# A change to a kernel

A Trainium2 kernel in Tile for eight cores. Each change is traced through the code before it is run; then its result is given, and at the end why.

## The inputs

From the reference program:

~~~python
D_MODEL = 2048
BATCH = 1
SEQ = 256
DEPTH = 1
CHUNK = 64
EPS = 1e-6
NEG_INF = -1e30
GMLP_BLOCK = 128
GMLP_GROUPS = 8
GMLP_WIDTH = 1024
GMLP_GROUP_DIM = GMLP_WIDTH // GMLP_GROUPS
ATT_HEADS = 16
ATT_HEAD_DIM = 64
ATT_WIDTH = ATT_HEADS * ATT_HEAD_DIM
LEFT_CHUNKS = 8
BAND = LEFT_CHUNKS + 1
MAX_REL = 256
N_BRANCH = 2
IN_COLS = 2 * GMLP_WIDTH + 3 * ATT_WIDTH + N_BRANCH * D_MODEL
N_GROUPS = 4
EXPERTS_PER_GROUP = 8
TOP_K = 2
D_EXPERT = 512
N_MOD = 6
kernel_name = 'hybrid_gmlp_bandattn_hmoe_adaln'
_drawn_inputs = setup_float32
def setup_float32(seed: int = 0) -> dict:
    key = jax.random.key(0)
    ks = jax.random.split(key, 24)
    f32 = jnp.float32
    L, D = DEPTH, D_MODEL
    def nrm(k, shape, scale):
        return jax.random.normal(k, shape, f32) * scale
    return {
        'x': nrm(ks[0], (BATCH, SEQ, D), 1.0),
        'c': nrm(ks[1], (BATCH, D), 1.0),
        'ada_w': nrm(ks[2], (L, D, N_MOD * D), 0.5 * D ** -0.5),
        'ada_b': nrm(ks[3], (L, N_MOD * D), 0.02),
        'norm1_g': 1.0 + nrm(ks[4], (L, D), 0.1),
        'w_in': nrm(ks[5], (L, D, IN_COLS), D ** -0.5),
        'gmlp_ln_g': 1.0 + nrm(ks[6], (L, GMLP_WIDTH), 0.1),
        'gmlp_ln_b': nrm(ks[7], (L, GMLP_WIDTH), 0.02),
        'gmlp_w_s': nrm(ks[8], (L, GMLP_GROUPS, GMLP_BLOCK, GMLP_BLOCK), GMLP_BLOCK ** -0.5),
        'gmlp_b_s': 1.0 + nrm(ks[9], (L, GMLP_GROUPS, GMLP_BLOCK), 0.1),
        'rel_bias': nrm(ks[10], (L, ATT_HEADS, 2 * MAX_REL + 1), 0.5),
        'w_branch_a': nrm(ks[11], (L, GMLP_WIDTH, D), GMLP_WIDTH ** -0.5),
        'w_branch_b': nrm(ks[12], (L, ATT_WIDTH, D), ATT_WIDTH ** -0.5),
        'w_out': nrm(ks[13], (L, D, D), D ** -0.5),
        'norm2_g': 1.0 + nrm(ks[14], (L, D), 0.1),
        'w_group': nrm(ks[15], (L, D, N_GROUPS), D ** -0.5),
        'w_expert': nrm(ks[16], (L, N_GROUPS, D, EXPERTS_PER_GROUP), D ** -0.5),
        'w1': nrm(ks[17], (L, N_GROUPS, EXPERTS_PER_GROUP, D, D_EXPERT), D ** -0.5),
        'w3': nrm(ks[18], (L, N_GROUPS, EXPERTS_PER_GROUP, D, D_EXPERT), D ** -0.5),
        'w2': nrm(ks[19], (L, N_GROUPS, EXPERTS_PER_GROUP, D_EXPERT, D), D_EXPERT ** -0.5),
        'final_g': 1.0 + nrm(ks[20], (D,), 0.1),
    }
def setup_float32(seed=0):
    import zlib
    import numpy as np
    out = dict(_drawn_inputs(seed))
    spreads = {}
    factors = {'ada_b': 2.756,
     'gmlp_ln_g': 4.019,
     'gmlp_ln_b': 30.306,
     'gmlp_b_s': 4.245,
     'rel_bias': 3.328}
    for name, (base, spread) in spreads.items():
        noise = np.random.default_rng([zlib.crc32(name.encode()), seed]).standard_normal(out[name].shape)
        drawn = base * np.exp(spread * noise) if base else spread * noise
        out[name] = jnp.asarray(drawn.astype(out[name].dtype))
    for name, factor in factors.items():
        out[name] = (out[name] * factor).astype(out[name].dtype)
    return out
def setup_inputs():
    return {k: jnp.asarray(v).astype(jnp.bfloat16) for k, v in setup_float32(0).items()}
~~~

## The kernel

This version passes the check below. Parts that the changes do not touch are left out, as marked.

~~~python
import contextlib
import concourse.bass as bass
from concourse import mybir
from concourse.masks import make_identity
from concourse.replica_groups import CoreAddress, get_dma_mask_from_physical, logical_to_physical_core_id
G = [list(range(8))]
F32 = mybir.dt.float32
BF = mybir.dt.bfloat16
ALU = mybir.AluOpType
AF = mybir.ActivationFunctionType
AX = mybir.AxisListType
EPS = 1e-6
DEPTH = 3
BUFS = 24
CAP = 128
WIN = 80
NEG = -1e30
def input_shard_spec():
    ax = ("core_a", "core_b", "hbm")
    pair = ("core_a", "core_b")
    return {
        "x": (None, "hbm", None),
        "norm2_g": (None, ax),
        "gmlp_ln_g": (None, pair),
        "gmlp_ln_b": (None, pair),
# ... lines 26 to 38 left out
class Stream:
    def __init__(self, tc, pool, bufs):
        self.tc, self.nc, self.pool, self.bufs = tc, tc.nc, pool, bufs
        self.srcs, self.tiles, self.used, self.gone, self.dmas = [], [], 0, set(), []
    def load(self, dst, src, depth=DEPTH):
        d = self.nc.sync.dma_start(out=dst, in_=src)
        if len(self.dmas) >= depth:
            self.tc.add_manual_dep(d.ins, self.dmas[-depth].ins.name, mybir.DependencyInfo(mybir.DependencyClass.Sync, mybir.DependencyReason.DATA), reason="queue depth")
        self.dmas.append(d)
    def add(self, shape, src, cut=1):
        self.srcs.append((shape, src, cut))
        return len(self.srcs) - 1
    def pump(self):
        while len(self.tiles) < len(self.srcs) and len(self.tiles) < self.used + self.bufs:
            shape, src, cut = self.srcs[len(self.tiles)]
            t = self.pool.tile(shape, BF, name=f"w{len(self.tiles)}", tag="w")
            n = shape[1] // cut
            for i in range(cut):
                if len(shape) == 4 and i:
                    for k in (0, 2):
                        self.load(t[:, i, k:k + 2], src[:, i, k:k + 2], DEPTH + 2)
                elif len(shape) == 4:
                    self.load(t[:, i], src[:, i], DEPTH + 1)
                else:
                    sl = slice(i * n, (i + 1) * n)
                    self.load(t[:, sl], src[:, sl])
            self.tiles.append(t)
    def get(self, i):
        assert i < len(self.tiles), (i, len(self.tiles))
        return self.tiles[i]
    def done(self, i):
        self.gone.add(i)
        while self.used in self.gone:
            self.used += 1
        self.pump()
def kernel(tc, ins, outs):
    nc = tc.nc
    out = outs[0]
    pid = nc.sync.partition_id()
    pv = nc.vector.partition_id()
    V, A, P_, GP = nc.vector, nc.scalar, nc.tensor, nc.gpsimd
    ET = mybir.EngineType
    with contextlib.ExitStack() as st:
        wpool = st.enter_context(tc.tile_pool(name="w", bufs=BUFS))
        sb = st.enter_context(tc.tile_pool(name="sb", bufs=1))
        ps = st.enter_context(tc.tile_pool(name="ps", bufs=8, space=bass.MemoryType.PSUM))
        st.enter_context(tc.manual_schedule(engines={ET.SP, ET.PE, ET.DVE, ET.Activation}))
        def T(shape, dt=F32, name=None, bufs=1, tag=None):
            return sb.tile(shape, dt, name=name, tag=tag or name, bufs=bufs)
        def PS(shape, dt=F32, name="p"):
            return ps.tile(shape, dt, name=name, tag="ps")
        def xchg(dst, src, name, rearrange=None):
            with tc.collective(replica_groups=G, shared_outs=[dst], sems=1, stream=name) as cc:
                (recv,) = cc.sems
                kw = {"rearrange": "R p S f -> S p R f"} if rearrange else {"repeat": "R p f -> S p R f"}
                cc.remote_dma_broadcast_einops(dst, src, remote_sem=recv, **kw)
                cc.wait_inc(recv, 16, acquire=[dst])
        PIECES = [range(i, i + 2) for i in (2, 0, 4, 6)]
        def spread(dst, src, name):
            with tc.collective(replica_groups=G, shared_outs=[dst[:]], sems=4, stream=name) as cc:
                sems = cc.sems
                for arm in tc.SwitchCoreId([ET.Pool], n=128):
                    me = arm.logical % 8
                    phys = [logical_to_physical_core_id(arm.logical - me + i, arm.node_id_4) for i in range(8)]
                    for recv, slots in zip(sems, PIECES):
                        taken, moves = 0, []
                        for i in slots:
                            r = (me // 2 ^ (3, 2, 1, 0)[i // 2]) * 2 + i % 2
                            reach = get_dma_mask_from_physical(phys[me], phys[r]) & ~taken
                            n = 4 if slots[0] < 4 else 8
                            free = [e for e in range(16) if reach >> e & 1][:n]
                            assert len(free) == n
                            mask = sum(1 << e for e in free)
                            taken |= mask
                            a = CoreAddress.from_physical(phys[r])
                            moves.append(bass.RemoteDMATransfer(dma_engine_mask=mask, srcs=[src[:, i]],
                                                                dsts=[bass.Dst(dst[:, r ^ me], rid=a.rid, pnc=a.pnc, write_sem=recv.sem)]))
                        cc.remote_dma_fused(moves)
                for recv, q, n in zip(sems, (4, 6, 2, 0), (8, 8, 16, 16)):
                    cc.wait_inc(recv, n, acquire=[dst[:, q:q + 2]])
        def swap(dst, src, name):
            with tc.collective(replica_groups=G, shared_outs=[dst], sems=1, stream=name) as cc:
                (recv,) = cc.sems
                for arm in tc.SwitchCoreId([ET.Pool], n=128):
                    me = arm.logical % 8
                    here, there = (logical_to_physical_core_id(arm.logical - me + i, arm.node_id_4) for i in (me, me ^ 1))
                    a = CoreAddress.from_physical(there)
                    mask = get_dma_mask_from_physical(here, there)
                    assert mask == 0xffff
                    cc.remote_dma_fused([bass.RemoteDMATransfer(dma_engine_mask=mask, srcs=[src], dsts=[bass.Dst(dst, rid=a.rid, pnc=a.pnc, write_sem=recv.sem)])])
                cc.wait_inc(recv, 16, acquire=[dst])
        def blocks(p):
            b = p // 2
            b1 = p // 4 * 2 + (b + 1) % 2
            return [(b1 + 2) % 4, (b + 2) % 4, b1, b]
        ws = Stream(tc, wpool, BUFS)
        x, ada, win = ins["x"], ins["ada_w"], ins["w_in"]
        xt = T([128, 2, 2048], BF, "xt", tag="b8", bufs=3)
        ws.load(xt[:, 0, :], x[0])
        def adat(part):
            c = bass.ds(pid * 256 + part * 2048, 256)
            return [ws.add([128, 8, 256], ada[0, h * 1024:(h + 1) * 1024, c].rearrange("(k p) f -> p k f", p=128)) for h in range(2)]
        odd = pid % 2
        def wcol(base, step):
            c = bass.ds((pid // 2) * 256 + base + odd * step, 256)
            return [ws.add([128, 8, 256], win[0, h * 1024:(h + 1) * 1024, c].rearrange("(k p) f -> p k f", p=128)) for h in range(2)]
        adaA = [adat(i) for i in range(2)]
        wv, wq, wk = wcol(1024, 3072), wcol(0, 2048), wcol(3072, 0)
        wgt = [ws.add([128, 8, 256], win[0, h * 1024:(h + 1) * 1024, bass.ds(pid * 256 + b, 256)].rearrange("(k p) f -> p k f", p=128))
               for b in (5120, 7168) for h in range(2)]
        wa = ws.add([128, 8, 256], ins["w_branch_a"][0].rearrange("(k p) f -> p k f", p=128))
        wb = ws.add([128, 8, 256], ins["w_branch_b"][0].rearrange("(k p) f -> p k f", p=128))
        wo = [ws.add([128, 8, 256], ins["w_out"][0, h * 1024:(h + 1) * 1024, :].rearrange("(k p) f -> p k f", p=128)) for h in range(2)]
        adaB = [adat(i) for i in range(2, 5)]
        adaC = [adat(5)]
        W1, W3, W2 = {}, {}, {}
        pblk = blocks(pid)
        def expert(d, name, g):
            if name != "w2":
                d[g] = [ws.add([128, 4, 512], ins[name][0, g, 0, h * 512:(h + 1) * 512, :].rearrange("(k p) f -> p k f", p=128)) for h in range(4)]
            else:
                d[g] = []
                for j in range(4):
                    cols = ins[name][0, g, 0, :, bass.ds(pblk[j] * 512, 512)]
                    if g == 3 and j == 3:
                        d[g].append(ws.add([128, 2, 4, 256], cols.rearrange("(k p) (c f) -> p c k f", p=128, c=2), 2))
                    else:
                        d[g].append(ws.add([128, 4, 512], cols.rearrange("(k p) f -> p k f", p=128), 2 if g == 3 and j == 2 else 1))
        for g in range(4):
            expert(W1, "w1", g)
            if g:
                expert(W2, "w2", g - 1)
            expert(W3, "w3", g)
        expert(W2, "w2", 3)
        ws.pump()
        rows = T([116, 128], BF, "rows")
        crow = T([16, 128], BF, "crow")
        A.dma_start(out=crow[:], in_=ins["c"][0].rearrange("(n f) -> n f", f=128))
        A.dma_start(out=rows[0:96, :], in_=ins["ada_b"][0].rearrange("(n f) -> n f", f=128))
        A.dma_start(out=rows[96:112, :], in_=ins["norm1_g"][0].rearrange("(n f) -> n f", f=128))
        A.dma_start(out=rows[112:114, :], in_=ins["norm2_g"][0].rearrange("(n f) -> n f", f=128))
        idf = T([128, 128], F32, "idf")
        make_identity(nc, idf[:])
        mhalf = T([128, 2], F32, "mhalf")
        GP.memset(mhalf[:], -0.5)
        one1 = T([128, 1], F32, "one1")
        V.memset(one1[:], 1.0)
        epsc = T([128, 1], F32, "epsc")
        V.memset(epsc[:], EPS)
        wsrc = T([128, 512], BF, "wsrc")
        V.memset(wsrc[:], 0.0)
        onesb = T([128, 128], BF, "onesb")
        V.memset(onesb[:], 1.0)
        eights = T([128, 128], BF, "eights")
        V.memset(eights[:], 640.0 / WIN)
        fives = T([128, 128], BF, "fives")
        V.memset(fives[:], 640.0 / CAP)
        onesf = T([128, 128], F32, "onesf")
        V.memset(onesf[:], 1.0)
        aT = [T([128, 4, 128], BF, f"aT{g}") for g in range(4)]
        for t in aT:
            V.memset(t[:], 0.0)
        S4 = T([64, 2, 4, 128], BF, "S4", tag="t2")
        V.memset(S4[:], 0.0)
        GP.affine_select(out=S4[:], in_=S4[:], compare_op=ALU.not_equal, fill=1.0, base=0, pattern=[[-128, 2], [1, 4], [-1, 128]], channel_multiplier=4)
        idb = T([128, 128], BF, "idb")
        V.tensor_copy(idb[:], idf[:])
        dum = T([128, 1], F32, "dum")
        A.activation(dum[:], one1[:], AF.Gelu)
        def rsqrt(dst, src):
            GP.tensor_tensor(out=dst, in0=src, in1=mhalf[:], op=ALU.pow)
        def warm(n):
            p = PS([128, 512], F32, "warm")
            for _ in range(n):
                P_.matmul(p[:], lhsT=wsrc[:, 0:128], rhs=wsrc[:], start=True, stop=True)
        pcT = PS([128, 16], BF, "pcT")
        P_.transpose(pcT[:], crow[:], idb[0:16, 0:16])
        th = T([128, 16], F32, "th")
        A.activation(th[:], pcT[:], AF.Tanh, scale=0.5)
        ch = T([128, 16], F32, "ch")
        V.tensor_scalar(ch[:], pcT[:], 0.5, None, op0=ALU.mult)
        cs = T([128, 16], BF, "cs")
        V.scalar_tensor_tensor(cs[:], in0=th[:], scalar=1.0, in1=ch[:], op0=ALU.add, op1=ALU.mult)
        rp = PS([128, 116], BF, "rp")
        P_.transpose(rp[:], rows[:], idb[0:116, 0:116])
        vecs = T([128, 116], F32, "vecs")
        V.tensor_copy(vecs[:, 0:114], rp[:, 0:114])
        abo = T([128, 6, 1, 2], F32, "abo")
        V.tensor_copy(abo[:], vecs[:, 0:96].rearrange("p (a s t) -> p a s t", a=6, s=8)[:, :, bass.ds(pv, 1), :])
        swap(xt[:, 1, :], xt[:, 0, :], "x")
        ss = T([128, 3], F32, "ss")
        scr = T([128, 2048], BF, "scr", tag="b4", bufs=4)
        scr1 = T([128, 1024], BF, "scr1", tag="b4", bufs=4)
        scr2 = T([128, 256], BF, "scr2")
        rin = T([128, 2], F32, "rin")
        rstd1 = T([128, 2], F32, "rstd1")
        xn = T([128, 2, 2048], BF, "xn", tag="b8", bufs=3)
        xo = T([128, 2, 256], BF, "xo")
        A.activation(scr[:], xt[:, 0, :], AF.Square, accum_out=ss[:, 0:1])
        A.activation(scr[:, 0:1024], xt[:, 1, 0:1024], AF.Square, accum_out=ss[:, 1:2])
        for tt in range(2):
            place = bass.ds(1 - pv % 2 if tt else pv % 2, 1)
            if tt:
                V.scalar_tensor_tensor(scr1[:], in0=xt[:, 1, 1024:], scalar=1.0, in1=xt[:, 1, 1024:], op0=ALU.mult, op1=ALU.mult, accum_out=ss[:, 2:3])
                V.tensor_tensor(out=ss[:, 1:2], in0=ss[:, 1:2], in1=ss[:, 2:3], op=ALU.add)
            V.tensor_scalar(rin[:, tt:tt + 1], ss[:, tt:tt + 1], 1.0 / 2048, EPS, op0=ALU.mult, op1=ALU.add)
            GP.tensor_tensor(out=rstd1[:, tt:tt + 1], in0=rin[:, tt:tt + 1], in1=mhalf[:, 0:1], op=ALU.pow)
            V.tensor_scalar(xn[:, place, :], xt[:, tt:tt + 1, :], rstd1[:, tt:tt + 1], None, op0=ALU.mult)
            V.tensor_copy(xo[:, place, :], xt[:, tt:tt + 1, bass.ds(pv * 256, 256)])
        def modulate(p, tiles, i, h):
            w = ws.get(tiles[i][h])
            for dt in range(2):
                for k in range(8):
                    P_.matmul(p[:, i, dt:dt + 1], lhsT=w[:, k, dt * 128:(dt + 1) * 128], rhs=cs[:, h * 8 + k:h * 8 + k + 1],
                              start=i == h == dt == k == 0, stop=i == len(tiles) - 1 and h == dt == 1 and k == 7)
            ws.done(tiles[i][h])
        def own(p, m0, name):
            n = p.shape[1]
            m = T([128, 2 * n], F32, name)
            V.tensor_tensor(out=m[:].rearrange("p (a t) -> p a t", t=2), in0=p[:], in1=abo[:, m0:m0 + n, 0, :], op=ALU.add)
            return m
        psA = PS([128, 2, 2], F32, "psA")
        hT0 = T([128, 16, 256], BF, "hT0", tag="b8", bufs=3)
        def xposes(q):
            tp = PS([128, 4, 256], BF, "tp")
            for j in range(4):
                for tt in range(2):
                    k = q * 4 + j
                    P_.transpose(tp[:, j, tt * 128:(tt + 1) * 128], xn[:, tt, k * 128:(k + 1) * 128], idb[:])
            if q % 2:
                A.copy(hT0[:, q * 4:q * 4 + 4, :], tp[:])
            else:
                V.tensor_copy(hT0[:, q * 4:q * 4 + 4, :], tp[:])
        modulate(psA, adaA, 0, 0)
        modulate(psA, adaA, 0, 1)
        modulate(psA, adaA, 1, 0)
        modulate(psA, adaA, 1, 1)
        mAs = own(psA, 0, "mAs")
        mAr = T([128, 8, 4], F32, "mAr")
        xchg(mAr[:], mAs[:], "modA")
        for q in range(4):
            xposes(q)
        wsp = T([64, 2, 2, 128], BF, "wsp")
        GP.dma_start(out=wsp[:], in_=ins["gmlp_w_s"][0].rearrange("g (p e) s -> p g e s", e=2))
        brow = T([1, 4, 256], BF, "brow")
        for i, src in enumerate((ins["gmlp_ln_g"][:, :], ins["gmlp_ln_b"][:, :], ins["gmlp_b_s"][0].rearrange("g t -> (g t)").unsqueeze(0), ins["final_g"][:].unsqueeze(0))):
            GP.dma_start(out=brow[:, i, :], in_=src)
        H = T([128, 4, 256], BF, "H", tag="s1")
        H32 = T([32, 4, 352], BF, "H32", tag="s5")
        rb = ins["rel_bias"][0, 0:4, :]
        GP.dma_start(out=H32[:], in_=bass.AP(rb.tensor, rb.offset + 129, [[1, 32], [513, 4], [1, 352]]))
        alt = T([128, 2, 8], F32, "alt")
        GP.memset(alt[:], 0.0)
        GP.memset(alt[:, 0, 0:8:2], 1.0)
        GP.memset(alt[:, 1, 1:8:2], 1.0)
        bitc = T([128, 6, 8], F32, "bitc")
        GP.memset(bitc[:], 0.0)
        for b in range(3):
            for i, v in ((b, 1.0), (3 + b, -1.0)):
                GP.memset(bitc[:, i, :].rearrange("p (h c l) -> p h c l", c=2, l=1 << b)[:, :, 1], v)
        J = T([128, 128], BF, "J")
        GP.memset(J[:], 0.0)
        GP.affine_select(out=J[:], in_=J[:], compare_op=ALU.not_equal, fill=1.0, base=-127, pattern=[[1, 128]], channel_multiplier=1)
        U = T([128, 128], BF, "U")
        GP.memset(U[:], 1.0)
        GP.affine_select(out=U[:], in_=U[:], compare_op=ALU.is_gt, fill=0.0, base=0, pattern=[[1, 128]], channel_multiplier=-1)
        iot = T([128, 128], BF, "iot")
        GP.iota(iot[:], pattern=[[1, 128]], base=1, channel_multiplier=0, allow_small_or_imprecise_dtypes=True)
        ball = T([128, 4, 256], BF, "ball")
        for i in range(2):
            p = PS([128, 512], F32, "pbr")
            P_.matmul(p[:], lhsT=onesb[0:1, :], rhs=brow[:, 2 * i:2 * i + 2, :], start=True, stop=True)
            A.copy(ball[:, 2 * i:2 * i + 2, :], p[:].rearrange("p (a b) -> p a b", a=2))
        lng, lnb, fgb = ball[:, 0, :], ball[:, 1, :], ball[:, 3, :]
        bsb = ball[:, 2, :].rearrange("p (g t) -> p g t", g=2)
        for i in range(2):
            p = PS([128, 2, 256], F32, "pH")
            for b in range(4):
                P_.matmul(p[32 * b:32 * b + 32], lhsT=idb[0:32, 0:32], rhs=H32[:, 2 * i:2 * i + 2, 32 * b:32 * b + 256], start=True, stop=True, tile_position=(0, 32 * b))
            A.copy(H[:, 2 * i:2 * i + 2, :], p[:])
        warm(5)
        mA = T([128, 32], F32, "mA")
        V.tensor_copy(mA[:].rearrange("p (a r t) -> p r a t", a=2, r=8), mAr[:].rearrange("p r (a t) -> p r a t", a=2))
        A1 = T([128, 16], F32, "A1")
        V.scalar_tensor_tensor(A1[:], in0=mA[:, 16:32], scalar=1.0, in1=vecs[:, 96:112], op0=ALU.add, op1=ALU.mult)
        hT = T([128, 16, 256], BF, "hT", tag="b8", bufs=3)
        for k in range(16):
            if k % 4 == 3:
                A.activation(hT[:, k, :], hT0[:, k, :], AF.Identity, bias=mA[:, k:k + 1], scale=A1[:, k:k + 1])
            else:
                V.tensor_scalar(hT[:, k, :], hT0[:, k, :], A1[:, k:k + 1], mA[:, k:k + 1], op0=ALU.mult, op1=ALU.add)
        role = T([128, 2, 1], F32, "role")
        V.tensor_copy(role[:], alt[:, :, bass.ds(pv, 1)])
        isg, isa = role[:, 0], role[:, 1]
        bits = T([128, 6, 1], F32, "bits")
        V.tensor_copy(bits[:], bitc[:, :, bass.ds(pv, 1)])
        vblk = blocks(pv)
        def tokmajor(w, tt):
            p = PS([128, 256], F32, "ptm")
            for k in range(16):
                P_.matmul(p[:], lhsT=hT[:, k, tt * 128:(tt + 1) * 128], rhs=ws.get(w[k // 8])[:, k % 8, :], start=k == 0, stop=k == 15)
            return p
        def chmajor(w, hf):
            p = PS([128, 256], F32, "pcm")
            for k in range(16):
                P_.matmul(p[:], lhsT=ws.get(w[k // 8])[:, k % 8, hf * 128:(hf + 1) * 128], rhs=hT[:, k, :], start=k == 0, stop=k == 15)
            return p
        def gone(w):
            for i in w:
                ws.done(i)
        vg = T([128, 2, 256], F32, "vg", tag="s2")
        vb = T([128, 2, 256], BF, "vb")
        lst = T([128, 2, 2], F32, "lst")
        for tt in range(2):
            p = tokmajor(wv, tt)
            A.activation(vg[:, tt, :], p[:], AF.Gelu, accum_out=lst[:, tt, 0:1])
# ... lines 355 to 376 left out
        QS = ((0, slice(0, 128)), (1, slice(128, 384)))
        def scores(h):
            hs = slice(h % 2 * 64, h % 2 * 64 + 64)
            sc = PS([128, 384], F32, "sc")
            for i, (q, kk, off) in enumerate(((0, 0, 0), (1, 0, 1), (1, 1, 0))):
                reg = sc[:, i * 128:(i + 1) * 128]
                P_.matmul(reg, lhsT=H[:, h, off * 128:(off + 1) * 128], rhs=J[:], start=True, stop=False)
                P_.matmul(reg, lhsT=qT[hs, h // 2, q * 128:(q + 1) * 128], rhs=kT[hs, h // 2, kk * 128:(kk + 1) * 128], start=False, stop=True)
            for qt, sl in QS:
                V.tensor_reduce(out=nmx[:, h, qt:qt + 1], in_=sc[:, sl], axis=AX.X, op=ALU.max, negate=True)
            for qt, sl in QS:
                A.activation(pex[:, h, sl], sc[:, sl], AF.Exp, bias=nmx[:, h, qt:qt + 1], accum_out=sme[:, h, qt:qt + 1])
        def probs(h):
            V.reciprocal(sme[:, h, :], sme[:, h, :])
            for qt, sl in QS:
                V.tensor_scalar(prb[:, h, sl], pex[:, h, sl], sme[:, h, qt:qt + 1], None, op0=ALU.mult)
        def turn(h):
            tpp = PS([128, 3, 128], BF, "tpp")
            for i in range(3):
                P_.transpose(tpp[:, i, :], prb[:, h, i * 128:(i + 1) * 128], idb[:])
            A.copy(pT[:, h], tpp[:])
        def gate(gi, dt):
            p = PS([128, 256], F32, "pg")
            for k in range(16):
                P_.matmul(p[:], lhsT=ws.get(wgt[gi * 2 + k // 8])[:, k % 8, dt * 128:(dt + 1) * 128], rhs=hT[:, k, :], start=k == 0, stop=k == 15)
            return p
        def values(hf):
            p = PS([128, 256], F32, "py")
            for h in (2 * hf, 2 * hf + 1):
                hs = slice(h % 2 * 64, h % 2 * 64 + 64)
                vs = slice(h * 64, h * 64 + 64)
                P_.matmul(p[hs, 0:128], lhsT=vb[:, 0, vs], rhs=pT[:, h, 0, :], start=True, stop=True)
                P_.matmul(p[hs, 128:256], lhsT=vb[:, 0, vs], rhs=pT[:, h, 1, :], start=True, stop=False)
                P_.matmul(p[hs, 128:256], lhsT=vb[:, 1, vs], rhs=pT[:, h, 2, :], start=False, stop=True)
            return p
        p = chmajor(wk, 0)
# ... lines 413 to 418 left out
        V.tensor_reduce(out=ls[:].rearrange("p a b -> p (a b)"), in_=lsr[:].rearrange("p r f -> p f r"), axis=AX.X, op=ALU.add)
        V.tensor_scalar(ls[:], ls[:], 1.0 / 1024, None, op0=ALU.mult)
        mu2 = T([128, 2], F32, "mu2")
        V.tensor_tensor(out=mu2[:], in0=ls[:, :, 0], in1=ls[:, :, 0], op=ALU.mult)
# ... lines 423 to 436 left out
        V.tensor_scalar(vg[:, 1, :], vg[:, 1, :], ls[:, 1, 0:1], rstdl[:, 1:2], op0=ALU.subtract, op1=ALU.mult)
        GP.tensor_tensor(out=vg[:, 1, :], in0=vg[:, 1, :], in1=lng, op=ALU.mult)
        GP.tensor_tensor(out=vn[:, 1, :], in0=vg[:, 1, :], in1=lnb, op=ALU.add)
        V.scalar_tensor_tensor(vg[:, 0, :], in0=vg[:, 0, :], scalar=ls[:, 0, 0:1], in1=lng, op0=ALU.subtract, op1=ALU.mult)
        V.scalar_tensor_tensor(vn[:, 0, :], in0=vg[:, 0, :], scalar=rstdl[:, 0:1], in1=lnb, op0=ALU.mult, op1=ALU.add)
        WT = T([128, 2, 128], BF, "WT")
        wtp = PS([128, 2, 2, 64], BF, "wtp")
        for g in range(2):
            for e in range(2):
                P_.transpose(wtp[:, g, e, :], wsp[:, g, e, :], idb[0:64, 0:64])
        V.tensor_copy(WT[:].rearrange("p g (t e) -> p g e t", e=2), wtp[:])
        V.memset(WT[64:128, :, 0:64], 0.0)
# ... lines 449 to 457 left out
        for g in range(2):
            pm = PS([128, 2, 128], F32, "pm")
            for nb in range(2):
                P_.matmul(pm[:, nb, :], lhsT=vn[:, nb, g * 128:(g + 1) * 128], rhs=WT[:, g, :], start=True, stop=True)
            V.tensor_tensor(out=yt[:, g, :].rearrange("p (a b) -> p a b", a=2), in0=pm[:], in1=bsb[:, g:g + 1, :].to_broadcast([128, 2, 128]), op=ALU.add)
        yr = []
# ... lines 464 to 471 left out
        Wg = T([64, 4, 4], BF, "Wg")
        GP.dma_start(out=Wg[:], in_=ins["w_group"][0].rearrange("(p e) f -> p e f", e=4))
        We = T([64, 4, 4, 8], BF, "We")
        for g in range(4):
            GP.dma_start(out=We[:, g], in_=ins["w_expert"][0, g].rearrange("(p e) f -> p e f", e=4))
        for dt in range(2):
            p = gate(1, dt)
# ... lines 479 to 489 left out
        def branch(w, which, dt):
            p = PS([128, 256], F32, "pb")
            for i in range(8):
                hf, j = i // 4, i % 4
                k = j * 2 + hf
                P_.matmul(p[:], lhsT=w[:, k, dt * 128:(dt + 1) * 128], rhs=yr[hf][:, j * 2 + which, :], start=i == 0, stop=i == 7)
            return p
# ... lines 497 to 502 left out
        ws.done(wb)
        for dt in range(2):
            p = branch(ws.get(wa), 0, dt)
            V.scalar_tensor_tensor(t2[:, dt, :], in0=tg[:, dt, :], scalar=1.0, in1=p[:], op0=ALU.add, op1=ALU.mult)
            V.tensor_tensor(out=pre[:, dt * 256:(dt + 1) * 256], in0=t1[:, dt, :], in1=t2[:, dt, :], op=ALU.add)
        ws.done(wa)
        prer = T([128, 8, 512], BF, "prer", tag="b8", bufs=3)
        xchg(prer[:], pre[:], "pre")
        xoT = T([128, 2, 256], F32, "xoT")
        pxo = PS([128, 2, 256], BF, "pxo")
        for dt in range(2):
            for tt in range(2):
                P_.transpose(pxo[:, dt, tt * 128:(tt + 1) * 128], xo[:, tt, dt * 128:(dt + 1) * 128], idb[:])
        V.tensor_copy(xoT[:], pxo[:])
        psB = PS([128, 3, 2], F32, "psB")
        for i in range(3):
            for h in range(2):
                modulate(psB, adaB, i, h)
        mB = own(psB, 2, "mB")
        def wout(dt):
            p = PS([128, 256], F32, "po")
            for k in range(16):
                P_.matmul(p[:], lhsT=ws.get(wo[k // 8])[:, k % 8, dt * 128:(dt + 1) * 128],
                          rhs=prer[:, k // 2, (k % 2) * 256:(k % 2) * 256 + 256], start=k == 0, stop=k == 15)
            return p
        po = [wout(dt) for dt in range(2)]
        ws.done(wo[0])
        ws.done(wo[1])
        g1h = T([128, 2], F32, "g1h")
        V.tensor_scalar(g1h[:], mB[:, 0:2], 0.5, None, op0=ALU.mult)
        A2 = T([128, 2], F32, "A2")
        V.scalar_tensor_tensor(A2[:], in0=mB[:, 4:6], scalar=1.0, in1=vecs[:, 112:114], op0=ALU.add, op1=ALU.mult)
        WrA = T([128, 2, 36], BF, "WrA")
        for dt in range(2):
            V.tensor_scalar(WrA[:, dt, :], Wr[:, dt, :], A2[:, dt:dt + 1], None, op0=ALU.mult)
        lgs = T([128, 75], F32, "lgs")
        x2T = T([128, 2, 256], F32, "x2T", tag="s4")
        x2b = T([128, 2, 256], BF, "x2b")
        sq = T([128, 2, 256], BF, "sq", tag="vb")
        for dt in range(2):
            V.scalar_tensor_tensor(x2T[:, dt, :], in0=po[dt][:], scalar=g1h[:, dt:dt + 1], in1=xoT[:, dt, :], op0=ALU.mult, op1=ALU.add)
            A.copy(x2b[:, dt, :], x2T[:, dt, :])
            V.tensor_tensor(out=sq[:, dt, :], in0=x2T[:, dt, :], in1=x2T[:, dt, :], op=ALU.mult)
        s2b = T([128, 2], BF, "s2b")
        V.tensor_copy(s2b[:], mB[:, 2:4])
        pc = PS([36, 1], F32, "pc")
        for dt in range(2):
            P_.matmul(pc[:], lhsT=Wr[:, dt, :], rhs=s2b[:, dt:dt + 1], start=dt == 0, stop=dt == 1)
        V.memset(lgs[:, 74:75], 0.0)
        V.tensor_copy(lgs[0:36, 74:75], pc[:])
        pl = PS([128, 2, 37], F32, "pl")
        for tt in range(2):
            for dt in range(2):
                P_.matmul(pl[:, tt, 0:36], lhsT=x2b[:, dt, tt * 128:(tt + 1) * 128], rhs=WrA[:, dt, :], start=dt == 0, stop=dt == 1)
            for dt in range(2):
                P_.matmul(pl[:, tt, 36:37], lhsT=sq[:, dt, tt * 128:(tt + 1) * 128], rhs=onesb[:, 0:1], start=dt == 0, stop=dt == 1)
        V.tensor_copy(lgs[:, 0:74], pl[:].rearrange("p a b -> p (a b)"))
        lgr = T([128, 8, 75], F32, "lgr", tag="s5")
        xchg(lgr[:], lgs[:], "lg")
        px2 = PS([128, 2, 256], F32, "px2")
        for tt in range(2):
            for dt in range(2):
                P_.transpose(px2[:, tt, dt * 128:(dt + 1) * 128], x2T[:, dt, tt * 128:(tt + 1) * 128], idf[:])
        x2 = T([128, 2, 256], F32, "x2")
        A.copy(x2[:], px2[:])
# ... lines 568 to 576 left out
        V.tensor_reduce(out=lg[:], in_=lgr[:].rearrange("p r f -> p f r"), axis=AX.X, op=ALU.add)
# ... lines 578 to 582 left out
        cdg = T([36, 36], F32, "cdg")
        V.tensor_scalar(cdg[:], idf[0:36, 0:36], lg[0:36, 74:75], None, op0=ALU.mult)
        pC36 = PS([128, 36], F32, "pC36")
        P_.matmul(pC36[:], lhsT=onesf[0:36, :], rhs=cdg[:], start=True, stop=True)
        warm(8)
        L = T([128, 2, 36], F32, "L")
# ... lines 589 to 593 left out
        V.tensor_reduce(out=gmx[:], in_=L[:, :, 0:4], axis=AX.X, op=ALU.max)
        pen = T([128, 2, 4], F32, "pen")
        V.tensor_tensor(out=pen[:], in0=L[:, :, 0:4], in1=gmx[:].to_broadcast([128, 2, 4]), op=ALU.is_ge)
        V.tensor_scalar(pen[:], pen[:], 1.0, 1e30, op0=ALU.subtract, op1=ALU.mult)
        em = T([128, 2, 4, 8], F32, "em")
        V.tensor_tensor(out=em[:], in0=L[:, :, 4:36].rearrange("p t (g e) -> p t g e", g=4), in1=pen[:].unsqueeze(3).to_broadcast([128, 2, 4, 8]), op=ALU.add)
# ... lines 600 to 604 left out
        V.tensor_tensor(out=sel[:], in0=emf, in1=top[:, :, 1:2].to_broadcast([128, 2, 32]), op=ALU.is_ge)
        sel4 = sel[:].rearrange("p t (g e) -> p t g e", g=4)
        pp = PS([128, 2, 4, 8], F32, "pp")
        for tt in range(2):
# ... lines 609 to 611 left out
            for tj in range(2):
                for g in range(3):
                    mms.append((pp[:, tt, g + 1:4, :], onesb, sel4[:, tj, g:g + 1, :].to_broadcast([128, 3 - g, 8])))
            for i, (o, l, r) in enumerate(mms):
                P_.matmul(o, lhsT=l[:], rhs=r, start=i == 0, stop=i == len(mms) - 1)
        pn = PS([128, 40], F32, "pn")
        for i, (o, l, r) in enumerate([(pn[:, 0:32], eights, sel[:, tt, :]) for tt in range(2)]
                                      + [(pn[:, 32:40], fives, sel4[:, tt, g]) for tt in range(2) for g in range(4)]):
            P_.matmul(o, lhsT=l[:], rhs=r, start=i == 0, stop=i == 9)
# ... lines 621 to 624 left out
        V.tensor_reduce(out=posm[:].rearrange("p (t e) -> p t e", t=2), in_=pos4[:].rearrange("p t g e -> p t e g"), axis=AX.X, op=ALU.max)
# ... lines 626 to 634 left out
        for hf in range(2):
            for dt in range(2):
# ... lines 637 to 640 left out
                if dt:
                    A.activation(xd[:, hf * 4:hf * 4 + 4, dt, :], p[:], AF.Identity, bias=mB[:, 2 + dt:3 + dt], scale=A2[:, dt:dt + 1])
                else:
                    V.tensor_scalar(xd[:, hf * 4:hf * 4 + 4, dt, :], p[:], A2[:, dt:dt + 1], mB[:, 2 + dt:3 + dt], op0=ALU.mult, op1=ALU.add)
        warm(13)
        XT = T([128, 8, 256], BF, "XT", tag="b4", bufs=4)
        xchg(XT[:], xd[:].rearrange("p s a b -> p s (a b)"), "xd", True)
        def gate2():
            mC = T([128, 16], F32, "mC", bufs=2)
            V.tensor_copy(mC[:], mCr[:].rearrange("p r f -> p (r f)"))
            return mC
        def combine(name):
            E = T([128, 2, 36], F32, "E" + name)
# ... lines 654 to 665 left out
            cmf = T([128, 2, 4, 1], F32, "cmf" + name)
            V.tensor_copy(cmf[:], cmb[:].rearrange("p t (g e) -> p t g e", g=4)[:, :, :, bass.ds(pv, 1)])
            return cmf
        def spill():
            room = [T([128, 2, 2048], BF, f"room{i}", tag="b8", bufs=3) for i in range(3)]
            def W(i, n):
                return room[i // 2][:, i % 2, :].rearrange("p (a b) -> p a b", a=n)
            wi = 0
            mC = gate2()
            g2o = T([128, 2], F32, "g2o")
            V.tensor_copy(g2o[:], mC[:, bass.ds(pv * 2, 2)])
            g2 = T([128, 256], F32, "g2b")
            p = PS([128, 256], F32, "pg2")
            for dt in range(2):
                dg = T([128, 128], F32, "dg")
                V.tensor_scalar(dg[:], idf[:], g2o[:, dt:dt + 1], None, op0=ALU.mult)
                P_.matmul(p[:, dt * 128:(dt + 1) * 128], lhsT=onesf[:], rhs=dg[:], start=True, stop=True)
            V.tensor_copy(g2[:], p[:])
            cmo = T([128, 2, 4], BF, "cmo")
# ... lines 685 to 689 left out
            for half in range(2):
                GP.iota(io2[:], pattern=[[1, 128]], base=half * CAP + 1, channel_multiplier=0, allow_small_or_imprecise_dtypes=True)
                Pm2 = W(0, 16).rearrange("p (t r) f -> p t r f", t=2)
                for tt in range(2):
# ... lines 694 to 696 left out
                for hf in range(2):
                    for dt in range(2):
                        p = PS([128, 4, 128], F32, "pd2")
                        for tt in range(2):
                            P_.matmul(p[:].rearrange("p a b -> p (a b)"), lhsT=xs[:, tt, dt * 128:(dt + 1) * 128],
                                      rhs=Pm2[:, tt, hf * 4:hf * 4 + 4, :].rearrange("p a b -> p (a b)"), start=tt == 0, stop=tt == 1)
                        V.tensor_scalar(xd2[:, hf * 4:hf * 4 + 4, dt, :], p[:], A2[:, dt:dt + 1], mB[:, 2 + dt:3 + dt], op0=ALU.mult, op1=ALU.add)
                XT2 = W(2, 8)
                xchg(XT2, xd2.rearrange("p s a b -> p s (a b)"), f"xd2{half}", True)
                V.tensor_copy(Po2[:], Pm2[:, :, bass.ds(pv, 1), :])
                pcw2 = PS([128, 4], F32, "pcw2")
                for tt in range(2):
# ... lines 709 to 711 left out
                for q in range(2):
                    tp2 = PS([128, 4, 2, 128], BF, "tp3")
                    for r in range(4):
                        for tt in range(2):
                            P_.transpose(tp2[:, r, tt, :], Pm2[:, tt, q * 4 + r, :], idb[:])
                    V.tensor_copy(PT2[:, q * 4:q * 4 + 4], tp2[:])
                Y2 = [PS([128, 512], F32, f"Z{n}") for n in range(4)]
                for g in range(4):
                    pu2 = []
                    for w in ("w1", "w3"):
                        p = PS([128, 512], F32, "up2")
                        for h in range(4):
                            t = W(4 + wi % 2, 4)
                            wi += 1
                            GP.dma_start(out=t, in_=ins[w][0, g, 0, h * 512:(h + 1) * 512, :].rearrange("(k p) f -> p k f", p=128))
                            for j in range(4):
                                k = h * 4 + j
# ... lines 729 to 735 left out
                    for j in range(4):
                        P_.transpose(tpa[:, j, :], act2[:, j * 128:(j + 1) * 128], idb[:])
                    aT2 = prb[:].rearrange("p a b -> p (a b)")[:, 0:512].rearrange("p (k f) -> p k f", k=4)
                    V.tensor_copy(aT2, tpa[:])
                    for k in range(4):
                        t = W(4 + wi % 2, 1)[:, 0, :]
                        wi += 1
                        GP.dma_start(out=t, in_=ins["w2"][0, g, 0, k * 128:(k + 1) * 128, :])
                        for n in range(4):
                            P_.matmul(Y2[n][:], lhsT=aT2[:, k, :], rhs=t[:, n * 512:(n + 1) * 512], start=g == 0 and k == 0, stop=g == 3 and k == 3)
# ... lines 746 to 748 left out
                yrv2 = W(2, 8)
                xchg(yrv2, ysd2, f"y2{half}", True)
                for tt in range(2):
                    pz2 = PS([128, 256], F32, "pz2")
# ... lines 753 to 757 left out
        owned = T([128, 4], F32, "owned")
        V.tensor_scalar(owned[:].unsqueeze(2), pn[:, 0:32].rearrange("p (g e) -> p g e", g=4)[:, :, bass.ds(pv, 1)], WIN / 640.0, None, op0=ALU.mult)
        keep = T([128, 1], F32, "keep")
        V.memset(keep[:], 1.0)
# ... lines 762 to 774 left out
        Po = T([128, 2, 1, 128], BF, "Po")
        V.tensor_copy(Po[:], Pm[:, :, bass.ds(pv, 1), :])
        PoC = T([128, 2, 4, 128], BF, "PoC", tag="s1")
        for tt in range(2):
# ... lines 779 to 792 left out
        def slotweights():
            pcw = PS([128, 4, 128], F32, "pcw")
            for tt in range(2):
                P_.matmul(pcw[:], lhsT=onesb[:], rhs=PoC[:, tt], start=tt == 0, stop=tt == 1)
            cwB = T([128, 4, 128], F32, "cwB", tag="s2")
            V.tensor_copy(cwB[:], pcw[:])
            return cwB
        YC = ((0, 512), (512, 512), (1024, 512), (1536, 256), (1792, 256))
        Y = [PS([128, n], F32, f"Y{c}") for c, n in YC]
        for g in range(4):
            first = nc.values_load(nums[0:1, g - 1:g], engines=(ET.PE, ET.DVE), min_val=0, max_val=CAP - WIN) if g else 0
            win = bass.ds(first, WIN)
            def up(wt, name):
                p = PS([128, 4, WIN], F32, name)
                for k in range(16):
                    for f in range(4):
                        P_.matmul(p[:, f, :], lhsT=ws.get(wt[k // 4])[:, k % 4, f * 128:(f + 1) * 128],
                                  rhs=XT[:, k // 2, bass.ds(first + (k % 2) * 128, WIN)], start=k == 0 and f == 0, stop=k == 15 and f == 3)
                    if k % 4 == 3:
                        ws.done(wt[k // 4])
                return p
# ... lines 814 to 816 left out
            if g == 0:
                cwB = slotweights()
                PT = T([128, 8, 2, 128], BF, "PT", tag="b4", bufs=4)
                for q in range(2):
                    tp2 = PS([128, 4, 2, 128], BF, "tp2")
                    for r in range(4):
                        for tt in range(2):
                            P_.transpose(tp2[:, r, tt, :], Pq[:, tt, q * 4 + r, :], idb[:])
                    V.tensor_copy(PT[:, q * 4:q * 4 + 4], tp2[:])
            V.tensor_tensor(out=sa[:], in0=sa[:], in1=cwB[:, g:g + 1, win].to_broadcast([128, 4, WIN]), op=ALU.mult)
# ... lines 827 to 834 left out
            if g == 1:
                mC = gate2()
                g2f = T([128, 2048], BF, "g2f")
                mCb = T([128, 16], BF, "mCb")
                for j, b in enumerate(vblk):
                    V.tensor_copy(mCb[:, 4 * j:4 * j + 4], mC[:, bass.ds(b * 4, 4)])
                for n in range(4):
                    p = PS([128, 512], F32, "pg2")
                    for i in range(4):
                        P_.matmul(p[:, i * 128:(i + 1) * 128], lhsT=mCb[:, n * 4 + i:n * 4 + i + 1].to_broadcast([128, 128]), rhs=idb[:], start=True, stop=True)
                    A.copy(g2f[:, n * 512:(n + 1) * 512], p[:])
                x2h = [T([128, 2, 256], BF, f"x2h{i}", tag=("yy", "vn")[i]) for i in range(2)]
# ... lines 847 to 853 left out
        PZ = [PS([128, 256], F32, "pz") for tt in range(2)]
        for i, (y, (c, n)) in enumerate(zip(Y, YC)):
            if i == 0:
                for tt in range(2):
                    for j, h in enumerate(x2h):
                        P_.matmul(PZ[tt][:], lhsT=idb[:], rhs=h[:, tt, :], start=j == 0, stop=False)
            w = ws.get(W2[3][min(i, 3)])
            for k in range(4):
# ... lines 862 to 874 left out
        HALF = (slice(0, 128), slice(128, 256))
        with tc.collective(replica_groups=G, shared_outs=[finr[:], fsr[:]], sems=5, stream="fin") as cc:
            sems = cc.sems
            def send(dst, src, sem):
                cc.remote_dma_broadcast_einops(dst, src, remote_sem=sem, repeat="R p f -> S p R f")
# ... lines 880 to 898 left out
        def norm(tt):
            V.tensor_reduce(out=sf[:, tt, 0:1], in_=fsr[:, tt].rearrange("p r f -> p f r"), axis=AX.X, op=ALU.add)
            A.activation(sf[:, tt, 1:2], sf[:, tt, 0:1], AF.Sqrt, scale=1.0 / 2048, bias=epsc[:])
        norm(0)
        for tt in range(2):
            V.reciprocal(sf[:, tt, 1:2], sf[:, tt, 1:2])
            A.activation(ot[:, tt, 7:8], finr[:, tt, 7:8], AF.Copy, scale=sf[:, tt, 1:2])
            for c0, c1, c2, eng in ((0, 4, 4, nc.sync), (4, 7, 8, A)) if tt else ((0, 2, 2, nc.sync), (2, 4, 4, nc.sync), (4, 7, 8, A)):
                V.tensor_scalar(ot[:, tt, c0:c1], finr[:, tt, c0:c1], sf[:, tt, 1:2], None, op0=ALU.mult)
                eng.dma_start(out=out[0, tt * 128:tt * 128 + 128, c0 * 256:c2 * 256], in_=ot[:, tt, c0:c2].rearrange("p r f -> p (r f)"))
# ... lines 909 to 911 left out
~~~

## The check

Each version is built for the chip and then run in the instruction-level simulator with its race detector on. The run must end, and the outputs must be finite and agree with the reference within bounds. A version can fail by a data race, a semaphore race, a deadlock, NaN or inf, wrong values, a read of memory that it has not written, or a refusal by the build. The simulator fills memory that was never written with NaN and refuses most reads of bytes that still belong to an earlier tile. Tile gives a tile its slot at its first write; tiles of one tag take their slots in the order in which the code first writes them, while other ready work may be reordered; a deadlock over slots is found when the kernel is built.

## Change 1, to the kernel above

~~~diff
--- before.py
+++ after.py
@@ -135,6 +135,9 @@
         x, ada, win = ins["x"], ins["ada_w"], ins["w_in"]
         xt = T([128, 2, 2048], BF, "xt", tag="b8", bufs=3)
         ws.load(xt[:, 0, :], x[0])
+        rows = T([30, 128], BF, "rows")
+        for t in range(2):
+            nc.sync.dma_start(out=rows[t * 6:t * 6 + 6, :], in_=ins["ada_b"][0].rearrange("(a n) -> a n", a=6)[:, bass.ds(pid * 256 + t * 128, 128)])
         def adat(part):
             c = bass.ds(pid * 256 + part * 2048, 256)
             return [ws.add([128, 8, 256], ada[0, h * 1024:(h + 1) * 1024, c].rearrange("(k p) f -> p k f", p=128)) for h in range(2)]
@@ -171,12 +174,10 @@
             expert(W3, "w3", g)
         expert(W2, "w2", 3)
         ws.pump()
-        rows = T([116, 128], BF, "rows")
         crow = T([16, 128], BF, "crow")
         A.dma_start(out=crow[:], in_=ins["c"][0].rearrange("(n f) -> n f", f=128))
-        A.dma_start(out=rows[0:96, :], in_=ins["ada_b"][0].rearrange("(n f) -> n f", f=128))
-        A.dma_start(out=rows[96:112, :], in_=ins["norm1_g"][0].rearrange("(n f) -> n f", f=128))
-        A.dma_start(out=rows[112:114, :], in_=ins["norm2_g"][0].rearrange("(n f) -> n f", f=128))
+        A.dma_start(out=rows[12:28, :], in_=ins["norm1_g"][0].rearrange("(n f) -> n f", f=128))
+        A.dma_start(out=rows[28:30, :], in_=ins["norm2_g"][0].rearrange("(n f) -> n f", f=128))
         idf = T([128, 128], F32, "idf")
         make_identity(nc, idf[:])
         mhalf = T([128, 2], F32, "mhalf")
@@ -203,6 +204,9 @@
         GP.affine_select(out=S4[:], in_=S4[:], compare_op=ALU.not_equal, fill=1.0, base=0, pattern=[[-128, 2], [1, 4], [-1, 128]], channel_multiplier=4)
         idb = T([128, 128], BF, "idb")
         V.tensor_copy(idb[:], idf[:])
+        upper = T([16, 32], BF, "upper")
+        V.memset(upper[:], 0.0)
+        V.tensor_copy(upper[:, 16:32], idf[0:16, 0:16])
         dum = T([128, 1], F32, "dum")
         A.activation(dum[:], one1[:], AF.Gelu)
         def rsqrt(dst, src):
@@ -219,12 +223,11 @@
         V.tensor_scalar(ch[:], pcT[:], 0.5, None, op0=ALU.mult)
         cs = T([128, 16], BF, "cs")
         V.scalar_tensor_tensor(cs[:], in0=th[:], scalar=1.0, in1=ch[:], op0=ALU.add, op1=ALU.mult)
-        rp = PS([128, 116], BF, "rp")
-        P_.transpose(rp[:], rows[:], idb[0:116, 0:116])
-        vecs = T([128, 116], F32, "vecs")
-        V.tensor_copy(vecs[:, 0:114], rp[:, 0:114])
-        abo = T([128, 6, 1, 2], F32, "abo")
-        V.tensor_copy(abo[:], vecs[:, 0:96].rearrange("p (a s t) -> p a s t", a=6, s=8)[:, :, bass.ds(pv, 1), :])
+        rp = PS([128, 30], BF, "rp")
+        P_.transpose(rp[:], rows[:], idb[0:30, 0:30])
+        vecs = T([128, 30], F32, "vecs")
+        V.tensor_copy(vecs[:], rp[:])
+        abo = vecs[:, 0:12].rearrange("p (t a) -> p a t", t=2)
         swap(xt[:, 1, :], xt[:, 0, :], "x")
         ss = T([128, 3], F32, "ss")
         scr = T([128, 2048], BF, "scr", tag="b4", bufs=4)
@@ -255,7 +258,7 @@
         def own(p, m0, name):
             n = p.shape[1]
             m = T([128, 2 * n], F32, name)
-            V.tensor_tensor(out=m[:].rearrange("p (a t) -> p a t", t=2), in0=p[:], in1=abo[:, m0:m0 + n, 0, :], op=ALU.add)
+            V.tensor_tensor(out=m[:].rearrange("p (a t) -> p a t", t=2), in0=p[:], in1=abo[:, m0:m0 + n, :], op=ALU.add)
             return m
         psA = PS([128, 2, 2], F32, "psA")
         hT0 = T([128, 16, 256], BF, "hT0", tag="b8", bufs=3)
@@ -284,9 +287,9 @@
         for i, src in enumerate((ins["gmlp_ln_g"][:, :], ins["gmlp_ln_b"][:, :], ins["gmlp_b_s"][0].rearrange("g t -> (g t)").unsqueeze(0), ins["final_g"][:].unsqueeze(0))):
             GP.dma_start(out=brow[:, i, :], in_=src)
         H = T([128, 4, 256], BF, "H", tag="s1")
-        H32 = T([32, 4, 352], BF, "H32", tag="s5")
+        H16 = T([16, 4, 368], BF, "H16", tag="s5")
         rb = ins["rel_bias"][0, 0:4, :]
-        GP.dma_start(out=H32[:], in_=bass.AP(rb.tensor, rb.offset + 129, [[1, 32], [513, 4], [1, 352]]))
+        GP.dma_start(out=H16[:], in_=bass.AP(rb.tensor, rb.offset + 129, [[1, 16], [513, 4], [1, 368]]))
         alt = T([128, 2, 8], F32, "alt")
         GP.memset(alt[:], 0.0)
         GP.memset(alt[:, 0, 0:8:2], 1.0)
@@ -314,13 +317,14 @@
         for i in range(2):
             p = PS([128, 2, 256], F32, "pH")
             for b in range(4):
-                P_.matmul(p[32 * b:32 * b + 32], lhsT=idb[0:32, 0:32], rhs=H32[:, 2 * i:2 * i + 2, 32 * b:32 * b + 256], start=True, stop=True, tile_position=(0, 32 * b))
+                for e, w in enumerate((idb[0:16, 0:32], upper[:])):
+                    P_.matmul(p[32 * b:32 * b + 32], lhsT=w, rhs=H16[:, 2 * i:2 * i + 2, 32 * b + 16 * e:32 * b + 16 * e + 256], start=e == 0, stop=e == 1, tile_position=(0, 32 * b))
             A.copy(H[:, 2 * i:2 * i + 2, :], p[:])
         warm(5)
         mA = T([128, 32], F32, "mA")
         V.tensor_copy(mA[:].rearrange("p (a r t) -> p r a t", a=2, r=8), mAr[:].rearrange("p r (a t) -> p r a t", a=2))
         A1 = T([128, 16], F32, "A1")
-        V.scalar_tensor_tensor(A1[:], in0=mA[:, 16:32], scalar=1.0, in1=vecs[:, 96:112], op0=ALU.add, op1=ALU.mult)
+        V.scalar_tensor_tensor(A1[:], in0=mA[:, 16:32], scalar=1.0, in1=vecs[:, 12:28], op0=ALU.add, op1=ALU.mult)
         hT = T([128, 16, 256], BF, "hT", tag="b8", bufs=3)
         for k in range(16):
             if k % 4 == 3:
@@ -531,7 +535,7 @@
         g1h = T([128, 2], F32, "g1h")
         V.tensor_scalar(g1h[:], mB[:, 0:2], 0.5, None, op0=ALU.mult)
         A2 = T([128, 2], F32, "A2")
-        V.scalar_tensor_tensor(A2[:], in0=mB[:, 4:6], scalar=1.0, in1=vecs[:, 112:114], op0=ALU.add, op1=ALU.mult)
+        V.scalar_tensor_tensor(A2[:], in0=mB[:, 4:6], scalar=1.0, in1=vecs[:, 28:30], op0=ALU.add, op1=ALU.mult)
         WrA = T([128, 2, 36], BF, "WrA")
         for dt in range(2):
             V.tensor_scalar(WrA[:, dt, :], Wr[:, dt, :], A2[:, dt:dt + 1], None, op0=ALU.mult)
~~~

### Trace

1. The hunks, in order.
 - `rows` shrinks from [116,128] to [30,128] and moves ahead of `adat`. Two sync-queue DMAs fill rows 0:6 and 6:12 from `ada_b`.
 - The Activation-queue DMA of all of `ada_b` is gone. `norm1_g` goes to rows 12:28 and `norm2_g` to 28:30.
 - A new tile `upper` [16,32] BF gets a memset and a copy from `idf[0:16, 0:16]`.
 - `rp` is [128,30] and `vecs` is [128,30]. `abo` becomes a view of `vecs`, and its dynamic copy is gone.
 - `own` drops one index of `abo`.
 - `H32` [32,4,352] becomes `H16` [16,4,368], tag `s5`.
 - The pH loop issues two matmuls per quadrant, with weights `idb[0:16, 0:32]` and `upper`.
 - `A1` and `A2` read `vecs[:, 12:28]` and `vecs[:, 28:30]`.

2. `ada_b` addressing. The old load put row n = flat elements 128n onward, and `abo[a, t]` was column a*16 + pv*2 + t, that is flat element a*2048 + pv*256 + t*128.
 The new source is `rearrange("(a n) -> a n", a=6)[:, bass.ds(pid * 256 + t * 128, 128)]`, with n = 12288/6 = 2048. Row t*6+a therefore holds flat elements a*2048 + pid*256 + t*128 onward, which is the same data.
 For core 0, t=0, a=0 the start is 0. For core 3, t=1, a=2 it is 4096+768+128 = 4992, and the old row was 2*16+3*2+1 = 39, with 39*128 = 4992. For core 7, t=1 the column range ends at 1792+128+128 = 2048, in bounds.
 `pid` belongs to `nc.sync`, which also issues these DMAs.

3. Is every row written before the transpose? The writes are 0:6, 6:12, 12:28 (2048/128 = 16 rows) and 28:30. The shard spec prints `"norm2_g": (None, ax)`, eight shards of 256 elements, so two rows. The total is 30 of 30, with disjoint ranges on two queues.
 The transpose reads `rows[:]`, so it depends on all four DMAs. The Trainium skill (DMA page) says DMAs on a queue do not complete in order, so queue position supplies no order here. The generated waits on each DMA's completion do, because all four are recorded writers of the tile that the transpose reads.
 The old tile left rows 114 and 115 unwritten; none is unwritten now.

4. Transposition and views. `P_.transpose(rp[:], rows[:], idb[0:30, 0:30])` has K = 30, output [128,30] BF, unit step and an even count, so 2-byte transpose pairs all fill aligned words. `rp` takes one PSUM slot as before.
 `V.tensor_copy(vecs[:], rp[:])` reads PSUM in BF and writes F32 SBUF, 30 columns each.
 `vecs[:, 0:12].rearrange("p (t a) -> p a t", t=2)` maps (a,t) to column t*6+a, matching step 2.

5. `own`. For `psA`, n = 2: `abo[:, 0:2, :]` is [128,2,2] with steps 1 and 6; in0 is PSUM [128,2,2] and the output view is [128,2,2]. There is only one PSUM input.
 For `psB`, m0 = 2 and n = 3: `abo[:, 2:5, :]` is [128,3,2]. The part-5 call is among the lines left out; with index 5 the view still has size 6.
 `vecs` has its own tag with one buffer and no later tile of that tag in the printed lines, so a late read of the view finds the same bytes. The reader's producer is the `vecs` copy, so its dependency follows the underlying tile.

6. The `vecs` offsets. `A1` wants the 16 norm1 rows, which are now columns 12 to 27. `A2` wants two norm2 rows, now 28 and 29. Both slices equal the row placement of step 3.

7. Slots and sync order. `rows` first gets its slot at the sync DMA; its tag is unshared. The two sync DMAs are not appended to `ws.dmas`, so `self.dmas[-depth]` still names the same stream loads. They read an input and write a fresh tile, so they wait on nothing that sits behind them on SP. No cycle forms with the Activation writes of rows 12:30, which are also free of inputs.

8. `H16` extent. The source AP is `[[1, 16], [513, 4], [1, 368]]` at offset 129. The largest element within a head is 129+15+367 = 511; the old one was 129+31+351 = 511. A head has 513, so nothing crosses over.
 All 16 x 4 x 368 elements are written. The widest read ends at 32*3 + 16 + 256 = 368, exactly the row.

9. Does the pair of matmuls rebuild the old block? `idb[0:16, 0:32]` has ones at m = p and zeros at m = 16..31. `upper` has ones at m = 16+p: its memset zeroes all 32 columns, then the copy puts the identity in 16:32.
 For output row 32b+m with m < 16 the sum is `H16[m, 32b + j]`, source 129+m+32b+j. For m = 16+p it is `H16[p, 32b+16+j]`, source 129+p+32b+16+j, which is 129+m+32b+j again. The old value was `H32[m, 32b+j]`, source 129+m+32b+j, so they are equal.
 At b = 0, m = 0, j = 0 this is 129; at b = 1, m = 20, j = 0 it is 181 on both sides; at b = 3, m = 31, j = 255 it is 129+31+96+255 = 511. The zero terms multiply finite inputs, so the sums are exact.

10. Accumulation flags. `p` is [128,2,256] F32, 2048 bytes, one bank. The order is b0 e0, b0 e1, b1 e0, and so on up to b3 e1. With `start=e == 0`, each e0 clears the bits of one quadrant only: the Trainium skill (PSUM page) gives a zero region of the bank times the quadrants written.
 The M = 32 output covers the whole quadrant, sets all 512 columns, and e1 adds there. A later b's start lies in another quadrant, so it cannot clear an earlier sum. All these matmuls use row position 0, so the row-tile collision hazard does not arise. `A.copy` to H follows the last matmul through the tile dependency.

11. Is K = 16 legal at `tile_position=(0, 32 * b)`? Weights and rhs start at partition 0 and the output at 32b, which the Trainium skill (TensorE page) asks to match the position. Both operands have 16 partitions and BF dtype, M = 32, N = 2*256 = 512. The 16 rows fit within a 32-row strip. A builder check on exact tile size is not shown; that remains the residual doubt.

12. Who writes `upper` first? The Pool-made `idf` feeds the V copy, as it feeds `idb` just above; the V memset precedes the V copy and overlaps it, so a dependency is tracked. The tile start is partition 0. The matmul reads after both.

13. Space. `s5` rises from 2816 to 2944 bytes (`lgr` needs 2400), and `upper` adds 64. `vecs` falls from 464 to 120 and the 48-byte `abo` is gone, so the raw sum falls by 200 bytes. `H16` still precedes `lgr` in `s5`, and its last reads are the pH matmuls, long before `lgr`.

14. Weighing. No printed line yields a fault. The riskiest access is the e1 matmul accumulating over `H16[:, ..., 32 * b + 16 : ...]`; it closes by `start=e == 0, stop=e == 1` and by the 368-wide tile. The forecast is a pass, with a small remainder for a builder objection to the 16-row tiled matmul.

Verdict before the run: it passes the check (chance of passing: 88 in 100).

### Result

The version passed the check.

## Why change 1 passed

A near version read memory that it had not written, or went out of bounds:

~~~text
concourse.bass_interp.WorkerFailure: Worker process crashed during simulation: 2 (exit code 1), 3 (exit code 1), 4 (exit code 1), 5 (exit code 1), 6 (exit code 1), 7 (exit code 1)
Worker 2 raised ValueError: rows_111: access pattern [[256, 6], [1, 256]] at element offset 0, with 2-byte elements, spans bytes [0, 512) of each partition, counted from the tensor's first byte there, but the tensor's bytes there are [0, 256). On trn2 a run past the end does not wrap into the next partition: it lands on whatever is allocated after the tensor in the same one. Keep the access inside the tensor, or allocate one tensor that covers the whole range
[cut]
~~~

From that version to this one:

~~~diff
--- before.py
+++ after.py
@@ -137,5 +137,6 @@
         ws.load(xt[:, 0, :], x[0])
         rows = T([30, 128], BF, "rows")
-        nc.sync.dma_start(out=rows[0:12, :].rearrange("(a t) f -> a t f", t=2), in_=ins["ada_b"][0].rearrange("(a n f) -> a n f", a=6, f=128)[:, bass.ds(pid * 2, 2), :])
+        for t in range(2):
+            nc.sync.dma_start(out=rows[t * 6:t * 6 + 6, :], in_=ins["ada_b"][0].rearrange("(a n) -> a n", a=6)[:, bass.ds(pid * 256 + t * 128, 128)])
         def adat(part):
             c = bass.ds(pid * 256 + part * 2048, 256)
@@ -227,5 +228,5 @@
         vecs = T([128, 30], F32, "vecs")
         V.tensor_copy(vecs[:], rp[:])
-        abo = vecs[:, 0:12].rearrange("p (a t) -> p a t", t=2)
+        abo = vecs[:, 0:12].rearrange("p (t a) -> p a t", t=2)
         swap(xt[:, 1, :], xt[:, 0, :], "x")
         ss = T([128, 3], F32, "ss")
~~~

The weakest place was how the `ada_b` values reach `rows`: the t and a indices must end up on different partitions, and an SBUF access pattern can reach partitions only through dim 0. The message reports a breach of it: a run past the tensor's end does not wrap into the next partition.

The near version wrote `rows[0:12, :].rearrange("(a t) f -> a t f", t=2)`. Its t dim steps one whole row of 128 elements. Folded with f it becomes the printed `[[256, 6], [1, 256]]`: a run of 256 elements, 512 bytes, in rows that hold 256 bytes. The second half would land in whatever follows `rows` in the same partition.

The passing version issues one DMA per t into `rows[t * 6:t * 6 + 6, :]`. Dim 0 steps one row, six partitions are written, and each run is 128 elements, 256 bytes, exactly the row. The strided selection is on the DRAM side: `[:, bass.ds(pid * 256 + t * 128, 128)]`.

Splitting by t changes the row order from a*2+t to t*6+a. The line `abo = vecs[:, 0:12].rearrange("p (t a) -> p a t", t=2)` follows that, and `abo[:, m0:m0 + n, :]` then reads column t*6+a. With the near version's `(a t)` view over these rows the biases would be permuted (not run).

The trace in hindsight. The forecast was right. Steps 2 to 4 decided it: they match the source of each row, the 30 rows written and the `(t a)` view. The numbers recount: 4992, 511, 181, a 2048-byte bank and a net fall of 200 bytes.

The gap is that no step tests the destination `rows[t * 6:t * 6 + 6, :]` against the dim-0 rule, which is where the near version broke, and step 14 ranks the `e1` matmul as riskiest instead.

Step 11 left open a builder objection to the 16-row matmul at `tile_position=(0, 32 * b)`; the run settles that the build and simulator accept it, nothing about a chip. Step 12's "Pool-made `idf`" guesses at the unprinted `make_identity`. Step 5 notes a call among left-out lines.

To carry over. When a DMA gathers a strided set into SBUF rows, check that the SBUF side walks partitions in dim 0 alone and that each run fits the tile's row; if the row order changes to allow this, check every view that reads the rows back.
